# A change to a kernel

A Trainium2 kernel in Tile. Each change is traced through the code before it is run; then its result is given, and at the end why.

## The inputs

From the reference program:

~~~python
D_MODEL = 2048
BATCH = 1
SEQ = 256
DEPTH = 2
HEAD_DIM = 64
A_HEADS = 16
A_KV_HEADS = 2
A_REP = A_HEADS // A_KV_HEADS
A_WINDOW = 128
B_HEADS = 16
B_PATTERNS = ((128, 1), (512, 4), (2048, 16))
BLK = 128
NUM_BUCKETS = 32
REL_MAX_DISTANCE = 2048
N_ATTN_HEADS = A_HEADS + B_HEADS
A_WIDTH = A_HEADS * HEAD_DIM
A_KV_WIDTH = A_KV_HEADS * HEAD_DIM
B_WIDTH = B_HEADS * HEAD_DIM
EVEN_MIX = A_WIDTH + B_WIDTH
EVEN_IN = 2 * A_WIDTH + 2 * A_KV_WIDTH + 4 * B_WIDTH
C_WIDTH = 2 * D_MODEL
C_GROUPS = 16
C_GROUP_DIM = C_WIDTH // C_GROUPS
C_CHUNK = 128
C_IN = 3 * C_WIDTH
N_EVEN = (DEPTH + 1) // 2
N_ODD = DEPTH // 2
EPS = 1e-6
NEG = -1e30
SCALE = HEAD_DIM ** -0.5
kernel_name = 'hybrid_swa_dilated_sgu_trunk'
_first_inputs = setup_inputs
_drawn_inputs = setup_inputs
def setup_inputs(seed: int = 0) -> dict:
    key = jax.random.key(seed)
    ks = jax.random.split(key, 14)
    f32 = jnp.float32
    nrm = lambda k, shape, sc: jax.random.normal(k, shape, f32) * sc
    return {
        'x': nrm(ks[0], (BATCH, SEQ, D_MODEL), 1.0),
        'ev_ln_g': 1.0 + nrm(ks[1], (N_EVEN, D_MODEL), 0.01),
        'ev_w_in': nrm(ks[2], (N_EVEN, D_MODEL, EVEN_IN), D_MODEL ** -0.5),
        'ev_qk_g': 1.0 + nrm(ks[3], (N_EVEN, 4, HEAD_DIM), 0.01),
        'ev_sinks': nrm(ks[4], (N_EVEN, A_HEADS), 1.0),
        'ev_w_out': nrm(ks[5], (N_EVEN, EVEN_MIX, D_MODEL), EVEN_MIX ** -0.5),
        'od_ln_g': 1.0 + nrm(ks[6], (N_ODD, D_MODEL), 0.01),
        'od_w_in': nrm(ks[7], (N_ODD, D_MODEL, C_IN), D_MODEL ** -0.5),
        'od_v_g': 1.0 + nrm(ks[8], (N_ODD, C_WIDTH), 0.01),
        'od_w_s': nrm(ks[9], (N_ODD, C_GROUPS, C_CHUNK, C_CHUNK), C_CHUNK ** -0.5),
        'od_b_s': 1.0 + nrm(ks[10], (N_ODD, C_GROUPS, C_CHUNK), 0.01),
        'od_w_out': nrm(ks[11], (N_ODD, C_WIDTH, D_MODEL), C_WIDTH ** -0.5),
        'rel_bias': nrm(ks[12], (NUM_BUCKETS, N_ATTN_HEADS), 0.2),
    }
def setup_inputs(seed=0):
    import zlib
    import numpy as np
    out = dict(_first_inputs(seed))
    spreads = {}
    factors = {'ev_ln_g': 8.0,
     'ev_qk_g': 8.0,
     'ev_sinks': 7.087,
     'od_ln_g': 8.0,
     'od_v_g': 8.0,
     'od_b_s': 8.0}
    for name, (base, spread) in spreads.items():
        noise = np.random.default_rng([zlib.crc32(name.encode()), seed]).standard_normal(out[name].shape)
        drawn = base * np.exp(spread * noise) if base else spread * noise
        out[name] = __import__('jax').numpy.asarray(drawn.astype(out[name].dtype))
    for name, factor in factors.items():
        out[name] = (out[name] * factor).astype(out[name].dtype)
    return out
def setup_inputs(seed=0):
    import zlib
    import numpy as np
    out = dict(_drawn_inputs(seed))
    spreads = {}
    factors = {'ev_sinks': 4.726, 'od_ln_g': 3.608, 'od_v_g': 8.0, 'od_b_s': 7.08}
    for name, (base, spread) in spreads.items():
        noise = np.random.default_rng([zlib.crc32(name.encode()), seed]).standard_normal(out[name].shape)
        drawn = base * np.exp(spread * noise) if base else spread * noise
        out[name] = __import__('jax').numpy.asarray(drawn.astype(out[name].dtype))
    for name, factor in factors.items():
        out[name] = (out[name] * factor).astype(out[name].dtype)
    return out
~~~

## The kernel

This version passes the check below.

~~~python
from contextlib import ExitStack
import numpy as np
import concourse.bass as bass
import concourse.tile as tile
from concourse import mybir
from concourse._compat import with_exitstack
from concourse.masks import make_identity
F32 = mybir.dt.float32
F32R = mybir.dt.float32r
I32 = mybir.dt.int32
AF = mybir.ActivationFunctionType
ALU = mybir.AluOpType
AX = mybir.AxisListType
P = 128
S = 256
D = 2048
KT = D // P
DH = 64
EVEN_IN = 6400
CW = 4096
EPS = 1e-6
NEG = -1e30
SCALE = DH ** -0.5
NBUCKET = 32
MAXD = 2048
L1, L2, WAIT0, WQ, X0, XW = 3, 5, 20, 2, 4, 8
@with_exitstack
def trunk(ctx, tc, x, xT, ev_g, w_in0, w_kva, qk_g, sinks, w_out0, od_g, w_in1, v_g, w_sT, b_s,
          w_out1, bias, badd, tri, out):
    nc = tc.nc
    cons = ctx.enter_context(tc.tile_pool(name="cons", bufs=1))
    wpool = ctx.enter_context(tc.tile_pool(name="wpool", bufs=4))
    big = ctx.enter_context(tc.tile_pool(name="big", bufs=27))
    mid = ctx.enter_context(tc.tile_pool(name="mid", bufs=9))
    tiny = ctx.enter_context(tc.tile_pool(name="tiny", bufs=4))
    ps = ctx.enter_context(tc.tile_pool(name="ps", bufs=1, space=bass.MemoryType.PSUM))
    dram = ctx.enter_context(tc.tile_pool(name="dram", bufs=1, space=bass.MemoryType.DRAM))
    def c4(shape, name, dt=F32):
        return big.tile(shape, dt, tag="c4", name=name)
    def m2(shape, name):
        return mid.tile(shape, F32, tag="m2", name=name)
    uid = [0]
    def nm(s):
        uid[0] += 1
        return f"{s}{uid[0]}"
    banks = {"g": [0, 1, 2, 3], "s": [4, 5], "t": [6], "u": [7], "x": [5, 6], "m": [7],
             "p1": [0], "p5": [1], "p7": [2], "p6": [3], "p3": [4], "p2": [0], "p4": [3]}
    turn = {}
    def psum(tag, bufs=1):
        n = turn[tag] = turn.get(tag, -1) + 1
        b = banks[tag][n % len(banks[tag])]
        return ps.tile([P, 512], F32, tag=f"b{b}", name=nm(tag))
    def rsqrt(xin, n, scale):
        a = tiny.tile([P, n], F32, tag=f"ra{n}", name=nm("ra"))
        nc.vector.tensor_scalar(a, xin, scale, EPS, op0=ALU.mult, op1=ALU.add)
        y = tiny.tile([P, n], F32, tag=f"ry{n}", name=nm("ry"))
        nc.vector.tensor_scalar(y.bitcast(I32), a.bitcast(I32), -0.5, float(0x5F3759DF),
                                op0=ALU.mult, op1=ALU.add)
        t = tiny.tile([P, n], F32, tag=f"rt{n}", name=nm("rt"))
        for _ in range(3):
            nc.vector.tensor_tensor(t, y, y, op=ALU.mult)
            nc.vector.scalar_tensor_tensor(t, t, -0.5, a, op0=ALU.mult, op1=ALU.mult)
            nc.vector.scalar_tensor_tensor(y, t, 1.5, y, op0=ALU.add, op1=ALU.mult)
        return y
    def wtile(w, kt, cw, fine=False):
        raw = wpool.tile([P, 2, 512], F32, tag="wraw", bufs=6, name=nm("wraw"))
        src = w[kt // 2].rearrange("p (k n) -> p k n", k=2)
        step = 1 if fine else 2
        for j in range(0, 2, step):
            nc.sync.dma_start(raw[:, j:j + step, :cw], src[:, j:j + step, :])
        hi = wpool.tile([P, 2, 512], F32R, tag="whi", name=nm("whi"))
        lo = wpool.tile([P, 2, 512], F32R, tag="wlo", name=nm("wlo"))
        for j in range(0, 2, step):
            js = slice(j, j + step)
            nc.scalar.copy(hi[:, js, :cw], raw[:, js, :cw])
            nc.vector.tensor_tensor(lo[:, js, :cw], raw[:, js, :cw], hi[:, js, :cw].bitcast(F32),
                                    op=ALU.subtract)
        return hi, lo
    def split(raw):
        hi = wpool.tile([P, 2, 512], F32R, tag="whi", name=nm("whi"))
        lo = wpool.tile([P, 2, 512], F32R, tag="wlo", name=nm("wlo"))
        nc.scalar.copy(hi, raw)
        nc.vector.tensor_tensor(lo, raw, hi.bitcast(F32), op=ALU.subtract)
        return hi, lo
    fillers = []
    def fill():
        while fillers:
            try:
                next(fillers[0])
                return
            except StopIteration:
                fillers.pop(0)
    def gemm(aT, nkt, w, cw, pre=None, last=False):
        acc = [(psum("g", 4), 0, 0, cw), (psum("g", 4), 1, 0, cw // 2 if last else cw)]
        if last:
            acc.append((psum("g", 4), 1, cw // 2, cw))
        for k0 in range(0, nkt, 2):
            if pre is not None:
                pre(k0)
            fine = pre is not None and k0 == 0
            whi, wlo = wtile(w, k0, cw, fine)
            work = [(g, k) for g in acc for k in range(2)]
            if fine:
                work.sort(key=lambda t: t[1])
            for n, ((bank, tt, a, b), k) in enumerate(work):
                kt = k0 + k
                ah, al = aT(kt)
                sl = slice(tt * P, (tt + 1) * P)
                st, en = kt == 0, kt == nkt - 1
                o = bank[:, :b - a]
                nc.tensor.matmul(o, ah[:, sl], whi[:, k, a:b], start=st, stop=False)
                nc.tensor.matmul(o, ah[:, sl], wlo[:, k, a:b], start=False, stop=False)
                nc.tensor.matmul(o, al[:, sl], whi[:, k, a:b], start=False, stop=en)
                if n % 2:
                    fill()
        return acc if last else [g[0] for g in acc]
    def quarter(aT, tt, odd):
        def get(j):
            h, l = aT(2 * j + odd)
            return h[:, tt * P:(tt + 1) * P], l[:, tt * P:(tt + 1) * P]
        return get
    def form(sT, f):
        def get(j):
            h, l = sT(j // 2)
            return h[:, f, j % 2, :], l[:, f, j % 2, :]
        return get
    def quarter_tile(w, c, k, s, name, pool=False):
        t = (c4([P, 2, 512], nm(name)) if pool else
             wpool.tile([P, 2, 512], F32, tag="wraw", bufs=6, name=nm(name)))
        nc.sync.dma_start(t, w[c][2 * s:2 * s + 2, :, k * 512:(k + 1) * 512]
                          .rearrange("j p n -> p j n"))
        return t
    def product(bank, a, parts, s, start, stop):
        hi, lo = parts
        for r in range(2):
            ah, al = a(2 * s + r)
            nc.tensor.matmul(bank, ah, hi[:, r, :], start=start and r == 0, stop=False)
            nc.tensor.matmul(bank, ah, lo[:, r, :], start=False, stop=False)
            nc.tensor.matmul(bank, al, hi[:, r, :], start=False, stop=stop and r == 1)
        fill()
    def tiles(aT, singles):
        for w, c, take in singles:
            acc = [psum("x"), psum("x")]
            for k0 in range(0, KT, 2):
                whi, wlo = wtile(w[c], k0, 512)
                for tt in range(2):
                    for k in range(2):
                        ah, al = aT(k0 + k)
                        sl = slice(tt * P, (tt + 1) * P)
                        st, en = k0 + k == 0, k0 + k == KT - 1
                        nc.tensor.matmul(acc[tt], ah[:, sl], whi[:, k, :], start=st, stop=False)
                        nc.tensor.matmul(acc[tt], ah[:, sl], wlo[:, k, :], start=False, stop=False)
                        nc.tensor.matmul(acc[tt], al[:, sl], whi[:, k, :], start=False, stop=en)
                    fill()
                if k0 == KT - 2:
                    take(c, acc)
                yield k0 == KT - 2
    def pair_first(aT, sT, w, c0, c1, box):
        a = {"p1": quarter(aT, 0, 0), "p5": form(sT, 0), "p3": form(sT, 3), "p6": form(sT, 1),
             "p7": form(sT, 2)}
        bank = {}
        add = lambda o, i: nc.vector.tensor_tensor(o, o, i, op=ALU.add)
        for s in range(4):
            b11 = quarter_tile(w, c0, 0, s, "b11", True)
            b12 = quarter_tile(w, c1, 0, s, "b12")
            b22 = quarter_tile(w, c1, 1, s, "b22")
            box["t2"].append(b11)
            for p in ("p1", "p5", "p3", "p6", "p7"):
                if s == 0:
                    bank[p] = psum(p)
                if p == "p5":
                    add(b11, b12)
                elif p == "p6":
                    add(b11, b22)
                elif p == "p7":
                    add(b12, b22)
                raw = b22 if p == "p3" else b12 if p == "p7" else b11
                product(bank[p], a[p], split(raw), s, s == 0, s == 3)
                if s == 3 and p == "p6":
                    p1, u2 = (m2([P, 512], nm(k)) for k in ("p1", "u2"))
                    nc.scalar.copy(p1, bank["p1"])
                    nc.vector.tensor_tensor(u2, p1, bank["p6"], op=ALU.subtract)
                    xs = m2([P, 512], nm("xs"))
                    nc.vector.tensor_tensor(xs, u2, bank["p5"], op=ALU.add)
                if s == 3 and p == "p7":
                    u3 = m2([P, 512], nm("u3"))
                    nc.vector.tensor_tensor(u3, u2, bank["p7"], op=ALU.add)
                    box["take_neg"](c1, (xs, xs), (bank["p3"], bank["p7"]))
                    box["sums"] = (p1, u3)
                yield
    def pair_rest(aT, w, c0, box):
        a2, a4 = quarter(aT, 0, 1), quarter(aT, 1, 1)
        p2, p4 = psum("p2"), psum("p4")
        for s in range(4):
            t2 = box["t2"][s]
            b21 = quarter_tile(w, c0, 1, s, "b21")
            product(p2, a2, split(b21), s, s == 0, s == 3)
            yield
            nc.vector.tensor_tensor(t2, t2, b21, op=ALU.add)
            product(p4, a4, split(t2), s, s == 0, s == 3)
            if s == 3:
                box["take2"](c0, box["sums"], (p2, p4))
            yield
    def mix(products, n, singles, m):
        done, hold = 0, 0
        for i in range(n):
            next(products)
            hold -= 1
            while done < (i + 1) * (m - 2) // n and hold <= 0:
                done += 1
                if next(singles):
                    hold = 2
        while done < m:
            done += 1
            next(singles)
    def pair_beside(aT, sT, w, c0, c1, singles, take_neg, take2):
        box = {"t2": [], "take_neg": take_neg, "take2": take2}
        ch = tiles(aT, singles)
        mix(pair_first(aT, sT, w, c0, c1, box), 20, ch, 8 * len(singles) - 8)
        mix(pair_rest(aT, w, c0, box), 8, ch, 8)
    wz = cons.tile([P, P], F32, name="wz")
    nc.vector.memset(wz, 0.0)
    wa = cons.tile([P, 1], F32, name="wa")
    nc.scalar.activation(wa, wz[:, 0:1], AF.Copy)
    warm = psum("t", 1)
    for _ in range(11):
        nc.tensor.matmul(warm[:, 0:P], wz, wz, start=True, stop=True)
    g0 = cons.tile([P, KT], F32, name="g0")
    nc.scalar.dma_start(g0, ev_g)
    ident = cons.tile([P, P], F32, name="ident")
    make_identity(nc, ident)
    xr = cons.tile([P, 2, D], F32, name="xr")
    hT = [None] * 4
    xTt = [None] * 4
    def load_hT(kt):
        q, r = divmod(kt, 4)
        if r == 0:
            hT[q] = (c4([P, 4, S], nm("hTh"), F32R), c4([P, 4, S], nm("hTl"), F32R))
            xTt[q] = c4([P, 4, S], nm("xT"))
        raw = xTt[q]
        nc.sync.dma_start(raw[:, r:r + 2, :],
                          xT[kt // 2].rearrange("p (k t) -> p k t", k=2))
        hi, lo = hT[q]
        for j in range(r, r + 2):
            gk = g0[:, 4 * q + j:4 * q + j + 1]
            nc.scalar.activation(hi[:, j, :], raw[:, j, :], AF.Copy, scale=gk)
            nc.vector.scalar_tensor_tensor(lo[:, j, :], raw[:, j, :], gk, hi[:, j, :].bitcast(F32),
                                           op0=ALU.mult, op1=ALU.subtract)
    def hTk(kt):
        hi, lo = hT[kt // 4]
        return hi[:, kt % 4, :], lo[:, kt % 4, :]
    ss0 = cons.tile([P, 2, 4], F32, name="ss0")
    def row_squares(tt, j):
        junk = m2([P, 512], nm("junk"))
        nc.scalar.activation(junk, xr[:, tt, j * 512:(j + 1) * 512], AF.Square,
                             accum_out=ss0[:, tt, j:j + 1])
    def load_x(tt):
        nc.sync.dma_start(xr[:, tt, :], x[tt * P:(tt + 1) * P, :])
    def row_rstd(ss, n, name):
        s2 = cons.tile([P, 2], F32, name=name + "s")
        nc.vector.tensor_reduce(s2, ss, axis=AX.X, op=ALU.add)
        r = rsqrt(s2, 2, 1.0 / n)
        keep = cons.tile([P, 2], F32, name=name)
        nc.vector.tensor_copy(keep, r)
        return keep
    def evac(acc, cw, func=AF.Copy, name="z", rs=None):
        z = c4([P, 2, 512], nm(name))
        for tt in range(2):
            nc.scalar.activation(z[:, tt, :cw], acc[tt][:, :cw], func, scale=rs[:, tt:tt + 1])
        return z
    def headnorm(z, nh):
        sq = c4([P, 2, 512], nm("sq"))
        w = nh * DH
        nc.gpsimd.tensor_tensor(sq[:, :, :w], z[:, :, :w], z[:, :, :w], op=ALU.mult)
        s = tiny.tile([P, 2 * nh], F32, tag=f"hs{nh}", name=nm("hs"))
        nc.vector.tensor_reduce(s.rearrange("p (t h) -> p t h", t=2),
                                sq[:, :, :w].rearrange("p t (h d) -> p t h d", d=DH),
                                axis=AX.X, op=ALU.add)
        r = rsqrt(s, 2 * nh, 1.0 / DH)
        return r
    def scaled(z, r, nh):
        w = nh * DH
        nc.gpsimd.tensor_tensor(
            z[:, :, :w].rearrange("p t (h d) -> p t h d", d=DH),
            z[:, :, :w].rearrange("p t (h d) -> p t h d", d=DH),
            r.rearrange("p (t h) -> p t h", t=2).unsqueeze(3).broadcast_to([P, 2, nh, DH]),
            op=ALU.mult)
    def pair_T(z, p0, n):
        tp = psum("t", 1)
        for j in range(n):
            for tt in range(2):
                nc.tensor.transpose(tp[:, j * 256 + tt * P:j * 256 + (tt + 1) * P],
                                    z[:, tt, (p0 + j) * P:(p0 + j + 1) * P], ident)
        return tp[:, :n * 256].rearrange("p (a t) -> p a t", a=n)
    def q_T(z, scale, box):
        q0 = c4([P, 4, P], nm("q0"))
        q1 = c4([P, 2, 4, P], nm("q1"), F32R)
        box.extend((q0, q1))
        for p0 in range(0, 4, 2):
            tp = pair_T(z, p0, 2)
            ps_ = slice(p0, p0 + 2)
            nc.scalar.activation(q1[:, 0, ps_, :], tp[:, :, P:2 * P], AF.Copy, scale=scale)
            nc.vector.scalar_tensor_tensor(q1[:, 1, ps_, :], tp[:, :, P:2 * P], scale,
                                           q1[:, 0, ps_, :].bitcast(F32),
                                           op0=ALU.mult, op1=ALU.subtract)
            nc.scalar.activation(q0[:, ps_, :], tp[:, :, 0:P], AF.Copy, scale=scale)
            yield
    def k_T(z, npair, box):
        k0 = c4([P, npair, P], nm("k0"))
        kh = c4([P, npair, S], nm("kh"), F32R)
        kl = c4([P, npair, S], nm("kl"), F32R)
        box.extend((k0, kh, kl))
        for p0 in range(0, npair, 2):
            tp = pair_T(z, p0, 2)
            ps_ = slice(p0, p0 + 2)
            nc.scalar.copy(kh[:, ps_, :], tp)
            nc.vector.tensor_tensor(kl[:, ps_, :], tp, kh[:, ps_, :].bitcast(F32), op=ALU.subtract)
            nc.scalar.copy(k0[:, ps_, :], tp[:, :, 0:P])
            yield
    def qk_norm(z):
        scaled(z, headnorm(z, 8), 8)
        return z
    def ka_norm(z):
        r = headnorm(z, 2)
        dup = c4([P, 2, 256], nm("kdup"))
        for j in range(2):
            nc.gpsimd.tensor_tensor(
                dup[:, :, j * 128:(j + 1) * 128].rearrange("p t (c d) -> p t c d", c=2),
                z[:, :, j * DH:(j + 1) * DH].unsqueeze(2).broadcast_to([P, 2, 2, DH]),
                r.rearrange("p (t h) -> p t h", t=2)[:, :, j:j + 1].unsqueeze(3)
                .broadcast_to([P, 2, 2, DH]),
                op=ALU.mult)
        return dup
    def bias_tile(mix, h):
        bt = c4([P, 4, 256], nm("bias"))
        nc.scalar.copy(bt, ba[:, mix:mix + 1, :].broadcast_to([P, 4, 256]))
        nc.gpsimd.dma_start(bt, bias[(mix * 16 + h) // 4].rearrange("p (h k) -> p h k", h=4),
                            accum_op=ALU.add)
        return bt
    def attention(mix, h0, first_bias, qTb, kTb, vfn, ydst):
        (q0, q1), (k0, kh, kl) = qTb, kTb
        bts = [first_bias, None]
        st = {}
        grp = {}
        def scores(i0):
            if i0 % 4 == 0:
                nmx = tiny.tile([P, 4, 2], F32, tag="nmx", name=nm("nmx"))
                mx = tiny.tile([P, 4, 2], F32, tag="mx", name=nm("mx"))
                l = tiny.tile([P, 4, 2], F32, tag="l", name=nm("l"))
                grp[i0 // 4] = (bts[i0 // 4], mx, nmx, l)
            bt, mx, nmx, l = grp[i0 // 4]
            pq = i0 // 2
            kp = (h0 + i0) // 8 if mix == 0 else pq
            sps = [psum("s", 2), psum("s", 2)]
            halves = [slice(0, 64), slice(64, 128)]
            for qpart, kpart, st_, en_ in ((0, kh, True, False), (0, kl, False, False),
                                           (1, kh, False, True)):
                for sp, half in zip(sps, halves):
                    nc.tensor.matmul(sp[:, 0:256], q1[half, qpart, pq, :], kpart[half, kp, :],
                                     start=st_, stop=en_)
            for sp, half in zip(sps, halves):
                nc.tensor.matmul(sp[:, 256:384], q0[half, pq, :], k0[half, kp, :],
                                 start=True, stop=True)
            for i, sp in zip((i0, i0 + 1), sps):
                h = h0 + i
                j = i % 4
                sb = m2([P, 384], nm("sb"))
                nc.vector.tensor_tensor_reduce(out=sb[:, 0:256], in0=sp[:, 0:256],
                                               in1=bt[:, j, :],
                                               scale=1.0, scalar=NEG, op0=ALU.add, op1=ALU.max,
                                               accum_out=mx[:, j, 1:2])
                nc.vector.tensor_tensor_reduce(out=sb[:, 256:384], in0=sp[:, 256:384],
                                               in1=bt[:, j, P:2 * P],
                                               scale=1.0, scalar=NEG, op0=ALU.add, op1=ALU.max,
                                               accum_out=mx[:, j, 0:1])
                if mix == 0:
                    nc.vector.tensor_scalar(nmx[:, j, :], mx[:, j, :], snk[:, h:h + 1], -1.0,
                                            op0=ALU.max, op1=ALU.mult)
                else:
                    nc.vector.tensor_scalar(nmx[:, j, :], mx[:, j, :], -1.0, None, op0=ALU.mult)
                pr = m2([P, 384], nm("pr"))
                nc.scalar.activation(pr[:, 0:256], sb[:, 0:256], AF.Exp, bias=nmx[:, j, 1:2],
                                     accum_out=l[:, j, 1:2])
                nc.scalar.activation(pr[:, 256:384], sb[:, 256:384], AF.Exp,
                                     bias=nmx[:, j, 0:1], accum_out=l[:, j, 0:1])
                st[i] = pr
        def ptrans(i):
            pr = st[i]
            tp = psum("t", 1)
            for b in range(3):
                nc.tensor.transpose(tp[:, b * P:(b + 1) * P], pr[:, b * P:(b + 1) * P], ident)
            pt = m2([P, 384], nm("pt"))
            nc.scalar.copy(pt, tp[:, 0:384])
            st[i] = pt
        ub = {}
        def pv(i):
            pt = st.pop(i)
            if i % 4 == 0:
                ub[0] = psum("u", 1)
            up = ub[0].rearrange("p (t h d) -> p t h d", t=2, d=DH)
            j = i % 4
            v0, v1 = vfn(i)
            nc.tensor.matmul(up[:, 0, j, :], pt[:, 256:384], v0, start=True, stop=True)
            nc.tensor.matmul(up[:, 1, j, :], pt[:, 0:128], v0, start=True, stop=False)
            nc.tensor.matmul(up[:, 1, j, :], pt[:, 128:256], v1, start=False, stop=True)
            if j == 3:
                _, mx, nmx, l = grp[i // 4]
                if mix == 0:
                    es = tiny.tile([P, 4, 2], F32, tag="es", name=nm("es"))
                    hh = h0 + i - 3
                    nc.vector.tensor_tensor(es, nmx,
                                            snk[:, hh:hh + 4].unsqueeze(2).broadcast_to([P, 4, 2]),
                                            op=ALU.add)
                    nc.scalar.activation(es, es, AF.Exp)
                    nc.vector.tensor_tensor(l, l, es, op=ALU.add)
                r = tiny.tile([P, 4, 2], F32, tag="rl", name=nm("rl"))
                nc.vector.reciprocal(r, l)
                yv = ydst.rearrange("p t (h d) -> p t h d", d=DH)[:, :, i - 3:i + 1, :]
                nc.vector.tensor_tensor(yv, up,
                                        r.rearrange("p h t -> p t h").unsqueeze(3)
                                        .broadcast_to([P, 2, 4, DH]), op=ALU.mult)
        for i in range(0, 8 + L2 + 1, 2):
            if i < 8:
                scores(i)
                if i == 0:
                    bts[1] = bias_tile(mix, h0 + 4)
            yield
            for k in (i, i + 1):
                if L1 <= k < 8 + L1:
                    ptrans(k - L1)
                if L2 <= k < 8 + L2:
                    pv(k - L2)
            yield
    def split_T(y, yT, q, tags):
        hi, lo = c4([P, 4, S], nm("yTh"), F32R), c4([P, 4, S], nm("yTl"), F32R)
        for p0 in range(0, 4, 2):
            tp = psum(*tags[(p0 // 2) % len(tags)])
            for j in range(2):
                for tt in range(2):
                    nc.tensor.transpose(tp[:, j * 256 + tt * P:j * 256 + (tt + 1) * P],
                                        y[:, tt, (p0 + j) * P:(p0 + j + 1) * P], ident)
            hs = hi[:, p0:p0 + 2, :].rearrange("p a t -> p (a t)")
            ls = lo[:, p0:p0 + 2, :].rearrange("p a t -> p (a t)")
            nc.scalar.copy(hs, tp)
            nc.vector.tensor_tensor(ls, tp, hs.bitcast(F32), op=ALU.subtract)
            if p0:
                yT[q] = (hi, lo)
            yield
    QA, GA, QB, KB, VB, GB = 0, 2, 4, 6, 8, 10
    yT0 = [None] * 4
    def gate_y(q, y, gate):
        nc.gpsimd.tensor_tensor(y, y, gate, op=ALU.mult)
        for _ in range(3):
            yield
        yield from split_T(y, yT0, q, [("t", 1)])
    in0 = lambda c, pre=None: gemm(hTk, KT, w_in0[c], 512, pre)
    acc = in0(QA, load_hT)
    box = []
    def first_evac():
        for _ in range(X0):
            yield
        for tt in range(2):
            load_x(tt)
            for _ in range(XW):
                yield
            for j in range(4):
                row_squares(tt, j)
                yield
        rs = row_rstd(ss0, D, "rstd0")
        box.append(rs)
        box.append(evac(acc, 512, rs=rs, name="qa"))
    fillers.append(first_evac())
    accq = in0(QA + 1)
    while len(box) < 2:
        fill()
    rs, zq = box
    zq1 = evac(accq, 512, rs=rs, name="qa")
    qk_norm(zq)
    acc1 = gemm(hTk, KT, w_kva, 256)
    qkg = cons.tile([P, 4], F32, name="qkg")
    nc.scalar.dma_start(qkg, qk_g)
    snk = cons.tile([P, 16], F32, name="snk")
    nc.scalar.dma_start(snk, sinks)
    ba = cons.tile([P, 2, 256], F32, name="ba")
    nc.scalar.dma_start(ba, badd.rearrange("m p k -> p m k"))
    gain = cons.tile([P, 2], F32, name="gain")
    for m in range(2):
        nc.vector.scalar_tensor_tensor(gain[:, m:m + 1], qkg[:, 2 * m:2 * m + 1], SCALE,
                                       qkg[:, 2 * m + 1:2 * m + 2], op0=ALU.mult, op1=ALU.mult)
    zkv = evac(acc1, 256, rs=rs, name="kva")
    dup = ka_norm(zkv)
    qk_norm(zq1)
    kTa = []
    ya = [None, None]
    yb = [None, None]
    def va(g):
        return lambda i: (zkv[:, 0, 128 + g * DH:128 + (g + 1) * DH],
                          zkv[:, 1, 128 + g * DH:128 + (g + 1) * DH])
    def attn_a(g, z):
        bt = bias_tile(0, 8 * g)
        if g == 0:
            for _ in range(WAIT0):
                yield
            yield from k_T(dup, 2, kTa)
        qTb = []
        yield from q_T(z, gain[:, 0:1], qTb)
        ya[g] = c4([P, 2, 512], nm("ya"))
        for _ in range(WQ):
            yield
        yield from attention(0, 8 * g, bt, qTb, kTa, va(g), ya[g])
    def attn_b(g, zq, zk, zv):
        bt = bias_tile(1, 8 * g)
        qTb, kTb = [], []
        yield from k_T(zk, 4, kTb)
        yield from q_T(zq, gain[:, 1:2], qTb)
        yb[g] = c4([P, 2, 512], nm("yb"))
        def vf(i):
            return zv[:, 0, i * DH:(i + 1) * DH], zv[:, 1, i * DH:(i + 1) * DH]
        for _ in range(WQ):
            yield
        yield from attention(1, 8 * g, bt, qTb, kTb, vf, yb[g])
    def gates(mix, g):
        base = GB if mix else GA
        gt = evac(in0(base + g), 512, AF.Silu, rs=rs, name="gt")
        def later():
            yield from gate_y(2 * mix + g, (yb if mix else ya)[g], gt)
        fillers.append(later())
    fillers.append(attn_a(0, zq))
    fillers.append(attn_a(1, zq1))
    gates(0, 0)
    gates(0, 1)
    for g in range(2):
        z = []
        for base in (KB, QB, VB):
            z.append(evac(in0(base + g), 512, rs=rs, name="zb"))
            if base != VB:
                qk_norm(z[-1])
        fillers.append(attn_b(g, z[1], z[0], z[2]))
    gates(1, 0)
    gates(1, 1)
    g1 = cons.tile([P, KT], F32, name="g1")
    nc.scalar.dma_start(g1, od_g)
    hT1 = [None] * 4
    ss1 = cons.tile([P, 2, 4], F32, name="ss1")
    def yTk(yT):
        def get(kt):
            while yT[kt // 4] is None:
                fill()
            return yT[kt // 4][0][:, kt % 4, :], yT[kt // 4][1][:, kt % 4, :]
        return get
    def resid(q, acc):
        for tt in range(2):
            xs = xr[:, tt, q * 512:(q + 1) * 512]
            nc.vector.tensor_tensor(xs, acc[tt], xs, op=ALU.add)
            junk = m2([P, 512], nm("junk"))
            nc.scalar.activation(junk, xs, AF.Square, accum_out=ss1[:, tt, q:q + 1])
    sT1 = [None] * 4
    def next_hT(q):
        hf = c4([P, 4, S], nm("hf"))
        for p0 in range(0, 4, 2):
            tp = psum("m")
            for j in range(2):
                for tt in range(2):
                    c = q * 512 + (p0 + j) * P
                    nc.tensor.transpose(tp[:, j * 256 + tt * P:j * 256 + (tt + 1) * P],
                                        xr[:, tt, c:c + P], ident)
            for j in range(2):
                kt = 4 * q + p0 + j
                nc.scalar.activation(hf[:, p0 + j, :], tp[:, j * 256:(j + 1) * 256], AF.Copy,
                                     scale=g1[:, kt:kt + 1])
            yield
        hi, lo = c4([P, 4, S], nm("hTh"), F32R), c4([P, 4, S], nm("hTl"), F32R)
        nc.scalar.copy(hi, hf)
        nc.vector.tensor_tensor(lo, hf, hi.bitcast(F32), op=ALU.subtract)
        hT1[q] = (hi, lo)
        yield
        sT1[q] = sums(hf)
    def sums(hf):
        e = hf.rearrange("p (j k) (t n) -> p j k t n", k=2, t=2)
        a11, a12, a21, a22 = (e[:, :, k, t, :] for t in range(2) for k in range(2))
        sf = c4([P, 4, 2, P], nm("sf"))
        tt = nc.vector.tensor_tensor
        tt(sf[:, 0], a22, a21, op=ALU.subtract)
        tt(sf[:, 1], sf[:, 0], a11, op=ALU.add)
        tt(sf[:, 2], a11, a21, op=ALU.subtract)
        tt(sf[:, 3], sf[:, 1], a12, op=ALU.subtract)
        sh, sl = c4([P, 4, 2, P], nm("sh"), F32R), c4([P, 4, 2, P], nm("sl"), F32R)
        nc.scalar.copy(sh, sf)
        nc.vector.tensor_tensor(sl, sf, sh.bitcast(F32), op=ALU.subtract)
        return sh, sl
    def sTk(sT):
        def get(q):
            while sT[q] is None:
                fill()
            return sT[q]
        return get
    for q in range(4):
        acc = gemm(yTk(yT0), KT, w_out0[q], 512)
        resid(q, acc)
        fillers.append(next_hT(q))
    rs1 = row_rstd(ss1, D, "rstd1")
    trit = cons.tile([P, P], F32, name="trit")
    nc.scalar.dma_start(trit, tri)
    bst = cons.tile([P, 16], F32, name="bst")
    nc.scalar.dma_start(bst, b_s)
    nrs1 = cons.tile([P, 2], F32, name="nrs1")
    nc.vector.tensor_scalar(nrs1, rs1, -1.0, None, op0=ALU.mult)
    in1 = lambda c: gemm(yTk(hT1), KT, w_in1[c], 512)
    ssv = cons.tile([P, 2, 8], F32, name="ssv")
    vt = [dram.tile([P, 2, 512], F32, name=f"vt{c}") for c in range(8)]
    def have_v(c, v):
        c -= 8
        for tt in range(2):
            junk = m2([P, 512], nm("junk"))
            nc.scalar.activation(junk, v[:, tt, :], AF.Square, accum_out=ssv[:, tt, c:c + 1])
        gv = m2([P, 512], nm("gv"))
        nc.gpsimd.dma_start(gv, v_g[:, c * 512:(c + 1) * 512])
        nc.gpsimd.tensor_tensor(v, v, gv.unsqueeze(1).broadcast_to([P, 2, 512]), op=ALU.mult)
        nc.gpsimd.dma_start(vt[c], v)
    def take(c, acc):
        have_v(c, evac(acc, 512, AF.Gelu, rs=rs1, name="v"))
    def take_sums(c, ap, bank, scale):
        v = c4([P, 2, 512], nm("v"))
        for tt in range(2):
            nc.vector.tensor_tensor(v[:, tt, :], ap[tt], bank[tt], op=ALU.add)
            nc.scalar.activation(v[:, tt, :], v[:, tt, :], AF.Gelu, scale=scale[:, tt:tt + 1])
        have_v(c, v)
    take_neg = lambda *t: take_sums(*t, nrs1)
    take2 = lambda *t: take_sums(*t, rs1)
    ug = {}
    def take_u(c, acc):
        ug[c] = evac(acc, 512, AF.Gelu, rs=rs1, name="u")
    def take_gate(c, acc):
        ug[c] = evac(acc, 512, AF.Silu, rs=rs1, name="gt")
    pair_beside(yTk(hT1), sTk(sT1), w_in1, 8, 9, [(w_in1, c, take) for c in (10, 11, 12)],
                take_neg, take2)
    pair_beside(yTk(hT1), sTk(sT1), w_in1, 13, 14,
                [(w_in1, 15, take), (w_in1, 0, take_u), (w_in1, 16, take_gate)], take_neg, take2)
    ws = []
    for j in range(2):
        t = c4([P, 8, P], nm("ws"))
        nc.gpsimd.dma_start(t, w_sT[j].rearrange("s (g t) -> s g t", g=8))
        nc.gpsimd.tensor_tensor(t, t, trit.unsqueeze(1).broadcast_to([P, 8, P]), op=ALU.mult)
        wsh, wsl = c4([P, 8, P], nm("wsh"), F32R), c4([P, 8, P], nm("wsl"), F32R)
        nc.scalar.copy(wsh, t)
        nc.vector.tensor_tensor(wsl, t, wsh.bitcast(F32), op=ALU.subtract)
        ws.append((wsh, wsl))
    rsv = row_rstd(ssv, CW, "rstdv")
    yT1 = [None] * 8
    def sgu(c, u, gate):
        y = c4([P, 2, 512], nm("y"))
        vc = c4([P, 2, 512], nm("vc"))
        nc.gpsimd.dma_start(vc, vt[c])
        vh, vl = c4([P, 2, 512], nm("vh"), F32R), c4([P, 2, 512], nm("vl"), F32R)
        for n in range(2):
            nc.scalar.activation(vh[:, n, :], vc[:, n, :], AF.Copy, scale=rsv[:, n:n + 1])
            nc.vector.scalar_tensor_tensor(vl[:, n, :], vc[:, n, :], rsv[:, n:n + 1],
                                           vh[:, n, :].bitcast(F32),
                                           op0=ALU.mult, op1=ALU.subtract)
        wsh, wsl = ws[c // 4]
        yield
        for gi in range(2):
            sp = psum("s", 2)
            o = sp.rearrange("p (n c) -> p n c", n=2)
            cs = slice(gi * 256, (gi + 1) * 256)
            g = (2 * c + gi) % 8
            nc.tensor.matmul(o, wsh[:, g, :], vh[:, :, cs], start=True, stop=False)
            nc.tensor.matmul(o, wsh[:, g, :], vl[:, :, cs], start=False, stop=False)
            nc.tensor.matmul(o, wsl[:, g, :], vh[:, :, cs], start=False, stop=True)
            nc.vector.scalar_tensor_tensor(y[:, :, cs], o, bst[:, 2 * c + gi:2 * c + gi + 1],
                                           u[:, :, cs], op0=ALU.add, op1=ALU.mult)
            yield
        while gate[0] is None:
            yield
        yield
        nc.gpsimd.tensor_tensor(y, y, gate[0], op=ALU.mult)
        yield
        yield
        yield from split_T(y, yT1, c, [("t", 1), ("u", 1)])
    for c in range(8):
        if not c:
            fillers.append(sgu(0, ug[0], [ug[16]]))
            continue
        u = evac(in1(c), 512, AF.Gelu, rs=rs1, name="u")
        box = [None]
        fillers.append(sgu(c, u, box))
        acc = in1(16 + c)
        box[0] = evac(acc, 512, AF.Silu, rs=rs1, name="gt")
    for q in range(4):
        acc = gemm(yTk(yT1), 32, w_out1[q], 512, last=q == 3)
        if q < 3:
            acc = [(acc[0], 0, 0, 512), (acc[1], 1, 0, 512)]
        for bank, tt, a, b in acc:
            o = m2([P, 512], nm("o"))
            cs = slice(q * 512 + a, q * 512 + b)
            nc.vector.tensor_tensor(o[:, :b - a], bank[:, :b - a], xr[:, tt, cs], op=ALU.add)
            nc.sync.dma_start(out[tt * P:(tt + 1) * P, cs], o[:, :b - a])
def _bucket(dist):
    n = np.maximum(dist, 0)
    half = NBUCKET // 2
    large = half + (np.log(np.maximum(n, 1) / half) / np.log(MAXD / half) * (NBUCKET - half)).astype(np.int32)
    return np.where(n < half, n, np.minimum(large, NBUCKET - 1)).astype(np.int32)
def _tiles(w, cw):
    k, n = w.shape
    t = w.reshape(k // 256, 2, P, n // cw, cw).transpose(3, 0, 2, 1, 4)
    return np.ascontiguousarray(t).reshape(n // cw, k // 256, P, 2 * cw)
def _layout(x, ev_ln_g, ev_w_in, ev_qk_g, ev_sinks, ev_w_out, od_ln_g, od_w_in, od_v_g, od_w_s,
            od_b_s, od_w_out, rel_bias):
    c = np.ascontiguousarray
    x2 = np.asarray(x)[0]
    d = P + np.arange(P)[:, None] - np.arange(2 * P)[None, :]
    cnt = ((d >= 0) & (d <= 128)).astype(np.int64) + ((d >= 0) & (d % 4 == 0)) + ((d >= 0) & (d % 16 == 0))
    badd = np.full((2, P, 2 * P), NEG, np.float32)
    badd[0][(d >= 0) & (d <= 127)] = 0.0
    badd[1][cnt > 0] = np.log(cnt[cnt > 0]).astype(np.float32)
    s = np.arange(P)
    tri = (s[:, None] <= s[None, :]).astype(np.float32)
    qk = np.asarray(ev_qk_g)[0]
    w0 = np.asarray(ev_w_in)[0]
    bias = np.asarray(rel_bias).T[:, _bucket(d)]
    w_sT = np.asarray(od_w_s)[0].transpose(2, 0, 1)
    return {
        "x": c(x2),
        "xT": _tiles(x2.T, S)[0],
        "ev_g": c(np.asarray(ev_ln_g)[0].reshape(KT, P).T),
        "w_in0": _tiles(np.concatenate([w0[:, :1024], w0[:, 1280:]], axis=1), 512),
        "w_kva": _tiles(w0[:, 1024:1280], 256)[0],
        "qk_g": c(np.concatenate([qk, qk], axis=1).T),
        "sinks": c(np.broadcast_to(np.asarray(ev_sinks)[0][None], (P, 16))),
        "w_out0": _tiles(np.asarray(ev_w_out)[0], 512),
        "od_g": c(np.asarray(od_ln_g)[0].reshape(KT, P).T),
        "w_in1": _tiles(np.asarray(od_w_in)[0], 512),
        "v_g": c(np.broadcast_to(np.asarray(od_v_g)[0][None], (P, CW))),
        "w_sT": c(w_sT.reshape(P, 2, 1024).transpose(1, 0, 2)),
        "b_s": c(np.asarray(od_b_s)[0].T),
        "w_out1": _tiles(np.asarray(od_w_out)[0], 512),
        "bias": c(bias.reshape(8, 4, P, 256).transpose(0, 2, 1, 3)).reshape(8, P, 1024),
        "badd": badd,
        "tri": tri,
    }
def kernel(**inputs):
    import concourse.bacc as bacc
    from concourse.bass_utils import run_bass_kernel_spmd
    nc = bacc.Bacc("TRN2", target_bir_lowering=False, num_devices=1)
    arrays, args = {}, []
    for name, a in _layout(**inputs).items():
        arrays[f"in_{name}_dram"] = a
        args.append(nc.dram_tensor(f"in_{name}_dram", a.shape, mybir.dt.from_np(a.dtype),
                                   kind="ExternalInput").ap())
    args.append(nc.dram_tensor("out_0_dram", (S, D), F32, kind="ExternalOutput").ap())
    with tile.TileContext(nc) as tc:
        trunk(tc, *args)
    r = run_bass_kernel_spmd(nc, [arrays], core_ids=[0])
    return r.results[0]["out_0_dram"].reshape(1, S, D)
~~~

## The check

Each version is built for the chip and then run in the instruction-level simulator with its race detector on. The run must end, and the outputs must be finite and agree with the reference within bounds. A version can fail by a data race, a semaphore race, a deadlock, NaN or inf, wrong values, a read of memory that it has not written, or a refusal by the build. The simulator fills memory that was never written with NaN and refuses most reads of bytes that still belong to an earlier tile. Tile gives a tile its slot at its first write; tiles of one tag take their slots in the order in which the code first writes them, while other ready work may be reordered; a deadlock over slots is found when the kernel is built.

## Change 1, to the kernel above

~~~diff
--- before.py
+++ after.py
@@ -34,7 +34,6 @@
     mid = ctx.enter_context(tc.tile_pool(name="mid", bufs=9))
     tiny = ctx.enter_context(tc.tile_pool(name="tiny", bufs=4))
     ps = ctx.enter_context(tc.tile_pool(name="ps", bufs=1, space=bass.MemoryType.PSUM))
-    dram = ctx.enter_context(tc.tile_pool(name="dram", bufs=1, space=bass.MemoryType.DRAM))
     def c4(shape, name, dt=F32):
         return big.tile(shape, dt, tag="c4", name=name)
     def m2(shape, name):
@@ -44,7 +43,7 @@
         uid[0] += 1
         return f"{s}{uid[0]}"
     banks = {"g": [0, 1, 2, 3], "s": [4, 5], "t": [6], "u": [7], "x": [5, 6], "m": [7],
-             "p1": [0], "p5": [1], "p7": [2], "p6": [3], "p3": [4], "p2": [0], "p4": [3]}
+             "p1": [0], "p5": [1], "p7": [2], "p6": [3], "p3": [4], "p2": [0], "p4": [3], "z": [1, 2, 4]}
     turn = {}
     def psum(tag, bufs=1):
         n = turn[tag] = turn.get(tag, -1) + 1
@@ -91,9 +90,10 @@
             except StopIteration:
                 fillers.pop(0)
     def gemm(aT, nkt, w, cw, pre=None, last=False):
-        acc = [(psum("g", 4), 0, 0, cw), (psum("g", 4), 1, 0, cw // 2 if last else cw)]
+        tag = "z" if last else "g"
+        acc = [(psum(tag), 0, 0, cw), (psum(tag), 1, 0, cw // 2 if last else cw)]
         if last:
-            acc.append((psum("g", 4), 1, cw // 2, cw))
+            acc.append((psum(tag), 1, cw // 2, cw))
         for k0 in range(0, nkt, 2):
             if pre is not None:
                 pre(k0)
@@ -124,11 +124,10 @@
             h, l = sT(j // 2)
             return h[:, f, j % 2, :], l[:, f, j % 2, :]
         return get
-    def quarter_tile(w, c, k, s, name, pool=False):
+    def quarter_tile(w, c, k, b, name, pool=True):
         t = (c4([P, 2, 512], nm(name)) if pool else
              wpool.tile([P, 2, 512], F32, tag="wraw", bufs=6, name=nm(name)))
-        nc.sync.dma_start(t, w[c][2 * s:2 * s + 2, :, k * 512:(k + 1) * 512]
-                          .rearrange("j p n -> p j n"))
+        nc.sync.dma_start(t, w[c][b:b + 2, :, k * 512:(k + 1) * 512].rearrange("j p n -> p j n"))
         return t
     def product(bank, a, parts, s, start, stop):
         hi, lo = parts
@@ -139,31 +138,33 @@
             nc.tensor.matmul(bank, al, hi[:, r, :], start=False, stop=stop and r == 1)
         fill()
     def tiles(aT, singles):
-        for w, c, take in singles:
+        for w, c, kt0, nkt, take in singles:
             acc = [psum("x"), psum("x")]
-            for k0 in range(0, KT, 2):
+            for k0 in range(kt0, kt0 + nkt, 2):
                 whi, wlo = wtile(w[c], k0, 512)
                 for tt in range(2):
                     for k in range(2):
                         ah, al = aT(k0 + k)
                         sl = slice(tt * P, (tt + 1) * P)
-                        st, en = k0 + k == 0, k0 + k == KT - 1
+                        st, en = k0 + k == kt0, k0 + k == kt0 + nkt - 1
                         nc.tensor.matmul(acc[tt], ah[:, sl], whi[:, k, :], start=st, stop=False)
                         nc.tensor.matmul(acc[tt], ah[:, sl], wlo[:, k, :], start=False, stop=False)
                         nc.tensor.matmul(acc[tt], al[:, sl], whi[:, k, :], start=False, stop=en)
                     fill()
-                if k0 == KT - 2:
+                last = k0 + 2 == kt0 + nkt
+                if last:
                     take(c, acc)
-                yield k0 == KT - 2
-    def pair_first(aT, sT, w, c0, c1, box):
+                yield last
+    def pair_first(aT, sT, w, c0, c1, blk, box):
         a = {"p1": quarter(aT, 0, 0), "p5": form(sT, 0), "p3": form(sT, 3), "p6": form(sT, 1),
              "p7": form(sT, 2)}
         bank = {}
         add = lambda o, i: nc.vector.tensor_tensor(o, o, i, op=ALU.add)
         for s in range(4):
-            b11 = quarter_tile(w, c0, 0, s, "b11", True)
-            b12 = quarter_tile(w, c1, 0, s, "b12")
-            b22 = quarter_tile(w, c1, 1, s, "b22")
+            b = blk + 2 * s
+            b11 = quarter_tile(w, c0, 0, b, "b11")
+            b12 = quarter_tile(w, c1, 0, b, "b12")
+            b22 = quarter_tile(w, c1, 1, b, "b22")
             box["t2"].append(b11)
             for p in ("p1", "p5", "p3", "p6", "p7"):
                 if s == 0:
@@ -188,12 +189,12 @@
                     box["take_neg"](c1, (xs, xs), (bank["p3"], bank["p7"]))
                     box["sums"] = (p1, u3)
                 yield
-    def pair_rest(aT, w, c0, box):
+    def pair_rest(aT, w, c0, blk, box):
         a2, a4 = quarter(aT, 0, 1), quarter(aT, 1, 1)
         p2, p4 = psum("p2"), psum("p4")
         for s in range(4):
             t2 = box["t2"][s]
-            b21 = quarter_tile(w, c0, 1, s, "b21")
+            b21 = quarter_tile(w, c0, 1, blk + 2 * s, "b21", False)
             product(p2, a2, split(b21), s, s == 0, s == 3)
             yield
             nc.vector.tensor_tensor(t2, t2, b21, op=ALU.add)
@@ -213,11 +214,15 @@
         while done < m:
             done += 1
             next(singles)
-    def pair_beside(aT, sT, w, c0, c1, singles, take_neg, take2):
+    def pair_beside(aT, sT, w, c0, c1, kt0, singles, lead, n1, n2, take_neg, take2):
         box = {"t2": [], "take_neg": take_neg, "take2": take2}
         ch = tiles(aT, singles)
-        mix(pair_first(aT, sT, w, c0, c1, box), 20, ch, 8 * len(singles) - 8)
-        mix(pair_rest(aT, w, c0, box), 8, ch, 8)
+        for _ in range(lead):
+            next(ch)
+        at = lambda kt: aT(kt0 + kt)
+        mix(pair_first(at, sT, w, c0, c1, kt0 // 2, box), 20, ch, n1)
+        mix(pair_rest(at, w, c0, kt0 // 2, box), 8, ch, n2)
+        assert next(ch, None) is None
     wz = cons.tile([P, P], F32, name="wz")
     nc.vector.memset(wz, 0.0)
     wa = cons.tile([P, 1], F32, name="wa")
@@ -607,7 +612,7 @@
     nc.vector.tensor_scalar(nrs1, rs1, -1.0, None, op0=ALU.mult)
     in1 = lambda c: gemm(yTk(hT1), KT, w_in1[c], 512)
     ssv = cons.tile([P, 2, 8], F32, name="ssv")
-    vt = [dram.tile([P, 2, 512], F32, name=f"vt{c}") for c in range(8)]
+    vt = [None] * 8
     def have_v(c, v):
         c -= 8
         for tt in range(2):
@@ -616,7 +621,7 @@
         gv = m2([P, 512], nm("gv"))
         nc.gpsimd.dma_start(gv, v_g[:, c * 512:(c + 1) * 512])
         nc.gpsimd.tensor_tensor(v, v, gv.unsqueeze(1).broadcast_to([P, 2, 512]), op=ALU.mult)
-        nc.gpsimd.dma_start(vt[c], v)
+        vt[c] = v
     def take(c, acc):
         have_v(c, evac(acc, 512, AF.Gelu, rs=rs1, name="v"))
     def take_sums(c, ap, bank, scale):
@@ -627,15 +632,10 @@
         have_v(c, v)
     take_neg = lambda *t: take_sums(*t, nrs1)
     take2 = lambda *t: take_sums(*t, rs1)
-    ug = {}
-    def take_u(c, acc):
-        ug[c] = evac(acc, 512, AF.Gelu, rs=rs1, name="u")
-    def take_gate(c, acc):
-        ug[c] = evac(acc, 512, AF.Silu, rs=rs1, name="gt")
-    pair_beside(yTk(hT1), sTk(sT1), w_in1, 8, 9, [(w_in1, c, take) for c in (10, 11, 12)],
-                take_neg, take2)
-    pair_beside(yTk(hT1), sTk(sT1), w_in1, 13, 14,
-                [(w_in1, 15, take), (w_in1, 0, take_u), (w_in1, 16, take_gate)], take_neg, take2)
+    pair_beside(yTk(hT1), sTk(sT1), w_in1, 8, 9, 0,
+                [(w_in1, c, 0, KT, take) for c in (10, 11, 12, 13)], 2, 20, 10, take_neg, take2)
+    for c in (14, 15):
+        take(c, in1(c))
     ws = []
     for j in range(2):
         t = c4([P, 8, P], nm("ws"))
@@ -649,12 +649,10 @@
     yT1 = [None] * 8
     def sgu(c, u, gate):
         y = c4([P, 2, 512], nm("y"))
-        vc = c4([P, 2, 512], nm("vc"))
-        nc.gpsimd.dma_start(vc, vt[c])
         vh, vl = c4([P, 2, 512], nm("vh"), F32R), c4([P, 2, 512], nm("vl"), F32R)
         for n in range(2):
-            nc.scalar.activation(vh[:, n, :], vc[:, n, :], AF.Copy, scale=rsv[:, n:n + 1])
-            nc.vector.scalar_tensor_tensor(vl[:, n, :], vc[:, n, :], rsv[:, n:n + 1],
+            nc.scalar.activation(vh[:, n, :], vt[c][:, n, :], AF.Copy, scale=rsv[:, n:n + 1])
+            nc.vector.scalar_tensor_tensor(vl[:, n, :], vt[c][:, n, :], rsv[:, n:n + 1],
                                            vh[:, n, :].bitcast(F32),
                                            op0=ALU.mult, op1=ALU.subtract)
         wsh, wsl = ws[c // 4]
@@ -678,23 +676,49 @@
         yield
         yield from split_T(y, yT1, c, [("t", 1), ("u", 1)])
     for c in range(8):
-        if not c:
-            fillers.append(sgu(0, ug[0], [ug[16]]))
-            continue
         u = evac(in1(c), 512, AF.Gelu, rs=rs1, name="u")
         box = [None]
         fillers.append(sgu(c, u, box))
         acc = in1(16 + c)
         box[0] = evac(acc, 512, AF.Silu, rs=rs1, name="gt")
+    sT2 = [None] * 4
+    def half_sums(q):
+        while yT1[4 + q] is None:
+            yield
+        hi, lo = yT1[4 + q]
+        yf = c4([P, 4, S], nm("yf"))
+        nc.vector.tensor_tensor(yf, hi.bitcast(F32), lo.bitcast(F32), op=ALU.add)
+        yield
+        sT2[q] = sums(yf)
+        yield
+    def store(q, tt, a, b, o):
+        cs = slice(q * 512 + a, q * 512 + b)
+        nc.sync.dma_start(out[tt * P:(tt + 1) * P, cs], o[:, :b - a])
+    def put(q, acc):
+        for tt in range(2):
+            o = m2([P, 512], nm("o"))
+            nc.vector.tensor_tensor(o, acc[tt], xr[:, tt, q * 512:(q + 1) * 512], op=ALU.add)
+            store(q, tt, 0, 512, o)
+    def put_half(q, acc):
+        for tt in range(2):
+            xs = xr[:, tt, q * 512:(q + 1) * 512]
+            nc.vector.tensor_tensor(xs, acc[tt], xs, op=ALU.add)
+    def put_sums(q, ap, bank, op):
+        for tt in range(2):
+            o = m2([P, 512], nm("o"))
+            nc.vector.tensor_tensor(o, ap[tt], bank[tt], op=ALU.add)
+            nc.vector.tensor_tensor(o, xr[:, tt, q * 512:(q + 1) * 512], o, op=op)
+            store(q, tt, 0, 512, o)
     for q in range(4):
-        acc = gemm(yTk(yT1), 32, w_out1[q], 512, last=q == 3)
-        if q < 3:
-            acc = [(acc[0], 0, 0, 512), (acc[1], 1, 0, 512)]
-        for bank, tt, a, b in acc:
-            o = m2([P, 512], nm("o"))
-            cs = slice(q * 512 + a, q * 512 + b)
-            nc.vector.tensor_tensor(o[:, :b - a], bank[:, :b - a], xr[:, tt, cs], op=ALU.add)
-            nc.sync.dma_start(out[tt * P:(tt + 1) * P, cs], o[:, :b - a])
+        fillers.append(half_sums(q))
+    pair_beside(yTk(yT1), sTk(sT2), w_out1, 0, 1, KT,
+                [(w_out1, 2, 0, 32, put), (w_out1, 1, 0, KT, put_half), (w_out1, 0, 0, KT, put_half)],
+                6, 18, 8, lambda *t: put_sums(*t, ALU.subtract), lambda *t: put_sums(*t, ALU.add))
+    for bank, tt, a, b in gemm(yTk(yT1), 32, w_out1[3], 512, last=True):
+        o = m2([P, 512], nm("o"))
+        nc.vector.tensor_tensor(o[:, :b - a], bank[:, :b - a],
+                                xr[:, tt, 3 * 512 + a:3 * 512 + b], op=ALU.add)
+        store(3, tt, a, b, o)
 def _bucket(dist):
     n = np.maximum(dist, 0)
     half = NBUCKET // 2
~~~

### Trace

1. The diff, in order.
- The DRAM pool goes. `banks` gains `"z": [1, 2, 4]`, used by `gemm(last=True)`.
- `quarter_tile` takes a block index `b`, and b11, b12 and b22 move to `c4` (b21 stays on `wraw`).
- `tiles` takes `kt0, nkt`. `pair_first` and `pair_rest` take `blk`. `pair_beside` takes `kt0, lead, n1, n2`, draws `lead` steps first and asserts exhaustion.
- `vt[c] = v` keeps eight `c4` tiles instead of DRAM tiles, and `sgu` reads them without `vc`.
- Chunks 13, 14, 15, 0 and 16 are computed by other routes.
- The output product uses `half_sums`, `sT2`, `put`, `put_half`, `put_sums` and singles on banks 5 and 6, then one plain gemm for column 3.

2. Do the generators come out even? First call: 4 singles of 8 steps = 32, against lead 2 + 20 + 10 = 32. Second call: 16 + 8 + 8 = 32, against 6 + 18 + 8 = 32. After the 32nd yield the generator ends, so `next(ch, None)` is None. The assertion holds both times.

3. Weight blocks: w_in1 has 8 row blocks, and `blk + 2*s` = 0, 2, 4, 6. w_out1 has 16, and 8, 10, 12, 14 plus the next one reach 15. `at(kt)` = `aT(16 + kt)` reads yT1[4..7], which matches `half_sums(q)` on `yT1[4 + q]`. In bounds and consistent.

4. Algebra of the output split. Rows 0..2047 of columns 0 and 1 are added into `xr` by `put_half`. Rows 2048..4095 come from the pair. `take_neg` gives the negated product, and `put_sums` with subtract computes xr - o; `take2` adds. `put_half` must come in code order before `put_sums`. Single 1 (column 1) ends at step 24 = 6 + 18, at the close of the first `mix`, whereas `box["take_neg"](c1, ...)` is called at pair step 20. In the `mix` loop, at i = 19 the count allowed is 20*16//20 = 16, and the two remaining steps run after the loop. So `put_sums` for column 1 reads `xr` and stores at the 20th `next(products)`, with singles at step 6 + 15 or so, before `put_half(1)` at step 24. Is the order of the call really so?

5. In `pair_first` the order of p is p1, p5, p3, p6, p7, so `take_neg` comes in the 20th piece (s = 3, p7). At that point `done` is at most 19*16//20 = 15, giving 21 single steps in all. Single 2 takes steps 1..16, column 1 takes 17..24. The call argument `c1` is 1, since the call passes `0, 1` as c0, c1. `put_half(1)` would therefore be traced after the store of column 1, and its contribution would never reach `out`. That would give wrong values, if the kernel builds. `take2` for column 0 is called at the eighth piece of `pair_rest`, with singles at 24 + at most 7*6//8 = 5, that is 29 of 32, so column 0 has the same defect.

6. PSUM tags in the output phase. `"x": [5, 6]` and `"t": [6]` share tag b6, and `ps` has `bufs=1`. In the first pair the fillers are `next_hT`, which draw on `"m"` = bank 7, so nothing meets the accumulators there. In the second pair the head filler is sgu(7). How far is it when the pair begins? `while gate[0] is None: yield` holds it during `in1(23)`, since `box[0]` is set only after that gemm. Between that line and the first `next(ch)` nothing calls `fill`.

7. First trips of the lead. `acc = [psum("x"), psum("x")]`: eight earlier draws, so acc[0] is b5 and acc[1] is b6. Step 1, k0 = 0: tt = 0 writes b5, then fill 1 (sgu leaves the gate loop and stops at the bare yield). tt = 1 writes b6, then fill 2 (the gate multiply). Step 2: fill 3 (second yield), then fill 4, which is `split_T` with p0 = 0 and tags `("t", 1)`, so `tp` is a new b6 tile. Its first write comes after acc[1]'s in code order.

8. When is acc[1] released? Its single is `(w_out1, 2, 0, 32, put)`: the group ends at kt = 31 and `put` reads it at step 16. Its matmuls for kt = 28..31 read `yT1[7]`, whose hi and lo are copied out of that same `tp`. So tp needs b6, b6 needs `put`, `put` needs kt = 28..31, and those need yT1[7], which needs tp. Could other ready work be reordered to break it? No: every link is a true data dependence or the one slot of b6, and first writes of one tag keep code order. The cycle closes in the build.

9. Could a `c4` shortage come first? First pair: hT1 8, sT1 8, b11 4, v10, v11 and v9, b12 and b22 = 25 of 27. At c = 7 of the sgu loop: hT1 8, v 1, ws 2, yT1 14, u, vh, vl = 28. hT1[0] is freed by matmuls of in1(23) that do not depend on vl. The old form had vc in place of the kept v, at the same count. No cycle is found there. In the output phase at sums(3): yT1 16, sT2[0..2] 6, b 3, sf, sh, sl = 28. The s = 0 products free b12, b22 and sT2[0] without sl. That one opens too.

10. The remaining new accesses. `half_sums` adds two SBUF tiles on VectorE, which is legal. `"z"` banks 1, 2 and 4 last held p5, p7 and p3, all read earlier. `vt` is written by `have_v` for c = 8..15 before any `sgu`.

11. Weighing: the b6 cycle is certain on every schedule and is met while slots are assigned, before any value is computed. The ordering of `put_half` after `put_sums` would give wrong values but is never reached. The forecast is a deadlock found by the build.

Verdict before the run: it deadlocks (chance of passing: 3 in 100).

### Result

The version deadlocked.

~~~text
DeadlockException: Deadlock detected!
Tile t1611_7994 (needed by I-7995, InstMatmult from kernel.py::445) is waiting for a slot of tag 'b6' of pool 'ps' (bufs=1); all of that tag's slots are held by x1602_7954.
Tile wraw1688_8344 (needed by I-8345, InstDMACopy from kernel.py::69) is waiting for a slot of tag 'wraw' of pool 'wpool' (bufs=6); all of that tag's slots are held by wraw1650_8153, wraw1656_8182, wraw1662_8212, wraw1668_8242, wraw1678_8287, wraw1683_8315.
If the tiles on a line above must be live at the same time, raise bufs= for their tag or give some of them another tag.
  line 775, in kernel: with tile.TileContext(nc) as tc:
~~~

## Trying a fix

Steps 7 and 8 found it: t1611 is sgu(7)'s transpose tile, x1602 the column 2 accumulator on b6. The held wraw1650 is single step 7, whose whi follows the first products', behind yT1[7] in c4. So put_half must run first, within the lead; that also mends step 5.

~~~diff
--- before.py
+++ after.py
@@ -713,6 +713,6 @@
         fillers.append(half_sums(q))
     pair_beside(yTk(yT1), sTk(sT2), w_out1, 0, 1, KT,
-                [(w_out1, 2, 0, 32, put), (w_out1, 1, 0, KT, put_half), (w_out1, 0, 0, KT, put_half)],
-                6, 18, 8, lambda *t: put_sums(*t, ALU.subtract), lambda *t: put_sums(*t, ALU.add))
+                [(w_out1, 1, 0, KT, put_half), (w_out1, 0, 0, KT, put_half), (w_out1, 2, 0, 32, put)],
+                8, 16, 8, lambda *t: put_sums(*t, ALU.subtract), lambda *t: put_sums(*t, ALU.add))
     for bank, tt, a, b in gemm(yTk(yT1), 32, w_out1[3], 512, last=True):
         o = m2([P, 512], nm("o"))
~~~

Column 1 needs only yT1[0..3] and ends at step 8, inside the lead, so b6 opens before any product needs c4. A lead of 6 would leave steps 7 and 8 behind product splits. Column 0 ends at step 16, before either put_sums on it; the count stays 8 + 16 + 8 = 32. In c4, 16 yT1 + 8 sT2 + 3 weight tiles fill exactly 27 slots, and s = 0 frees some. A hidden fault in values remains possible. Chance of passing: 87 in 100.

The patched version passed the check.

The pass confirms that the reordered singles with a lead of 8 build, and that the output agrees within bounds; the patched version was not run on a chip. The patch cures the fault for the check and keeps the whole change; two single steps move from the first `mix` into the lead. Neither the reorder nor the lead was tested alone. "before either put_sums on it" is false: column 0 has one `put_sums`, from `take2`.

## Why change 1 failed

The deciding rules come from the stated check and the code: tiles of one tag are first written in code order, and b6 has one slot. Before the change the output product's accumulators took banks 0 to 3, so the last transposes had b6 free.

The second fault has its own rule: Tile orders conflicting accesses as the code traces them. A store traced before `put_half` adds to `xr` keeps the old `xr`, and no wait can bring the later sum into `out`.

On a chip. The build stops while the instructions are being ordered, so no program exists and nothing reaches a chip.

The trace in hindsight. The forecast was right. Steps 6 and 7 decided it, with the cycle of step 8.

Step 1, "b11, b12 and b22 move to `c4`": b11 was already there (`"b11", True`); only b12 and b22 moved. Step 8, "whose hi and lo are copied out of that same `tp`": `tp` holds kt 28 and 29; 30 and 31 come from tag u. The cycle stands.

The patched version's pass settles step 9's `c4` doubt for the first pair and the sgu loop. Its output-phase count is settled only for a lead of 8, where the sums come before the first b11. The second fault, `put_sums` before `put_half` (21 of 24 steps, then 29 of 32), recounts correctly but was never run alone; the patched order removes it.

To carry over. When a new accumulator borrows a PSUM bank that pending generators also use, count the fills to each generator's next draw, and check whether the accumulator's own later operands, or any tile queued before its last read, come through that same bank.
